# A change to a kernel

A Trainium2 kernel in Tile. Each change is traced through the code before it is run; then its result is given, and at the end why.

## The inputs

From the reference program:

~~~python
D_MODEL = 1024
BATCH = 1
SEQ = 512
DEPTH = 2
N_MIXERS = 4
RMS_EPS = 1e-6
LN_EPS = 1e-5
NEG_INF = -1e30
BIG = 1e9
D_FF = -(-8 * D_MODEL // (3 * 256)) * 256
CONV_WIDTH = 31
NSA_HEAD_DIM = 64
NSA_HEADS = D_MODEL // NSA_HEAD_DIM
NSA_KV_GROUPS = 4
NSA_CMP_BLOCK = 32
NSA_CMP_STRIDE = 16
NSA_SLC_BLOCK = 64
NSA_TOP_N = 16
NSA_LOCAL_BLOCKS = 2
NSA_WINDOW = 512
NSA_Q_CHUNK = 32
NSA_PROJ = NSA_HEADS * NSA_HEAD_DIM + 6 * NSA_KV_GROUPS * NSA_HEAD_DIM + 3 * NSA_HEADS
ROPE_THETA = 500000.0
ROPE_DIMS = NSA_HEAD_DIM // 4
S5_GROUP = 16
S5_STATE = 64
S5_N_GROUPS = D_MODEL // S5_GROUP
POOL_WINDOWS = (2, 4, 8, 16)
POOL_GROUP = D_MODEL // len(POOL_WINDOWS)
kernel_name = 'hybrid_conv_nsa_s5_pool_trunk'
~~~

The reference program's inputs, by name, type and shape:

~~~text
x: float32 [1, 512, 1024]
positions: int32 [512]
norm_mix: float32 [2, 1024]
norm_ffn: float32 [2, 1024]
ffn_w_in: float32 [2, 1024, 5632]
ffn_w_out: float32 [2, 2816, 1024]
conv_w_in: float32 [1, 1024, 2048]
conv_b_in: float32 [1, 2048]
conv_w_dw: float32 [1, 31, 1024]
conv_b_dw: float32 [1, 1024]
conv_ln_g: float32 [1, 1024]
conv_ln_b: float32 [1, 1024]
conv_w_out: float32 [1, 1024, 1024]
nsa_w_in: float32 [1, 1024, 2608]
nsa_q_gain: float32 [1, 64]
nsa_k_gain: float32 [1, 3, 64]
nsa_cmp_pos: float32 [1, 2, 32, 64]
nsa_cmp_w1: float32 [1, 2, 2048, 64]
nsa_cmp_b1: float32 [1, 2, 64]
nsa_cmp_w2: float32 [1, 2, 64, 64]
nsa_w_out: float32 [1, 1024, 1024]
s5_lam_re: float32 [0, 64, 64]
s5_lam_im: float32 [0, 64, 64]
s5_log_step: float32 [0, 64]
s5_b_re: float32 [0, 64, 64, 16]
s5_b_im: float32 [0, 64, 64, 16]
s5_c_re: float32 [0, 64, 16, 64]
s5_c_im: float32 [0, 64, 16, 64]
s5_d: float32 [0, 1024]
s5_w_glu: float32 [0, 1024, 2048]
s5_b_glu: float32 [0, 2048]
pool_w: float32 [0, 4, 256, 256]
pool_scale: float32 [0, 1024]
~~~

## The kernel

This version passes the check below. Parts that the changes do not touch are left out, as marked.

~~~python
import math
from contextlib import ExitStack
import numpy as np
import concourse.bass as bass
import concourse.tile as tile
from concourse import mybir
from concourse._compat import with_exitstack
F32 = mybir.dt.float32
F32R = mybir.dt.float32r
BF16 = mybir.dt.bfloat16
I32 = mybir.dt.int32
AF = mybir.ActivationFunctionType
ALU = mybir.AluOpType
AX = mybir.AxisListType
PSUM = bass.MemoryType.PSUM
P = 128
T = 512
D = 1024
NK = 8
FF = 2816
NF = 22
DH = 64
TAPS = 31
NCMP = 31
NEG = -1e30
RMS_EPS = 1e-6
LN_EPS = 1e-5
SCALE = DH ** -0.5
V_NM0, V_NF0, V_NM1, V_NF1 = 0, 8, 16, 24
V_BA, V_BG, V_BDW, V_LNG, V_LNB = 32, 40, 48, 56, 64
V_QG, V_KG, V_CB = 72, 73, 76
V_INVF, V_SGN, V_ISR, V_NISR = 78, 79, 80, 81
NVEC = 82
C_ID = 0
C_CADD = 128
C_CMUL = C_CADD + 256
NCST = C_CMUL + 128
N_MASK = 0
N_VM = 128
N_SEL = N_VM + 256
N_ST = N_SEL + 64
N_E = N_ST + 12
NNSA = N_E + 768
DVE_CONV = (0, 1)
PE_CONV = (2, 3, 4, 5, 6, 7)
LN_ORDER = (0, 1)
BAND_BUFS = 3
LOADED = 3
SPLIT = {7: 2}
EH = 2
TAPS_AT = {2: (2, 4), 3: (3, 5), 4: (3, 5), 5: (3, 5), 6: (7, 3, 3), 7: (4, 6, 3), 8: (4, 2)}
NLN = len(LN_ORDER)
PH_B = 48
NPH = PH_B + 8 * len(PE_CONV)
WARM0 = 10
WARMS = {"t": 8, "r": 9}
SUM_V = (0, 3)
QV_ORDER = (0, 1, 2, 3, 4, 5, 6, 7, 8, 9)
VW = (304, 256)
NSA_HOOKS = ("", "", "a", "b", "", "", "", "lc")
BESIDE = {
    2: {"b": "vc w"},
    3: {"b": "r0 r1 w"},
    4: {"b": "r2 w", 3: "m1 h1"},
    5: {"b": "r3 w i1 f0", 3: "s0123", 5: "y0 e0"},
    6: {"b": "r4 w f1", 4: "s45 ak", 5: "y1", 6: "e1", 7: "tk"},
    7: {"b": "ck w", 5: "bk r5"},
    8: {2: "n0 n1 mv w r6", 6: "N2 N3"},
    9: {"b": "x2 x3 d2 w r7", 4: "N4 N5 x4 x5"},
    10: {"b": "r8 w k2 d4", 2: "m0 h0", 4: "s6789 a0", 7: "t0"},
    11: {"b": "c0 w", 5: "b0 r9 i0"},
    12: {1: "q0 q1 w m0q r10", 5: "yc"},
    13: {1: "q2 q3 w r11 k4", 5: "p0", 6: "p1"},
}
# ... lines 75 to 81 stand in the diff
        "P3.1 P3.2  P3.3 P3.4  wd P3.5  w0 -  w1").split()
SQB = 4
Q2B = 4
FFN_H = ((1, 1), (3, 0))
NREG = 5
NST = NF - NREG
NB = 7
EARLY = 4
OPERAND_AT = {0: 0, 2: 1, 3: 2, 4: 3}
OUT_ORDER = [(m, b) for b in range(3) for m in range(2)] + [(m, b) for m in range(2, NK) for b in range(3)]
OUT_N = 256
EDGE = 24
APART = 16
def _two_pi_pieces():
    rest, out = 2.0 * math.pi, []
    for _ in range(4):
        e = math.floor(math.log2(rest))
        q = 2.0 ** (e - 4)
        piece = math.floor(rest / q) * q
        out.append(piece)
        rest -= piece
    out.append(float(np.float32(rest)))
    return out
class Ordered:
    def __init__(self, tc, eng, on):
        self.tc, self.eng, self.on = tc, eng, on
    def __getattr__(self, name):
        f = getattr(self.eng, name)
        def g(*a, **kw):
            z = f(*a, **kw)
            return self.tc.keep_in_program_order(z) if self.on[0] else z
        return g
class Engines:
    def __init__(self, tc, on):
        self.vector, self.scalar, self.tensor = (Ordered(tc, e, on) for e in (tc.nc.vector, tc.nc.scalar, tc.nc.tensor))
        self.gpsimd, self.sync = Ordered(tc, tc.nc.gpsimd, on), tc.nc.sync
@with_exitstack
def trunk(ctx: ExitStack, tc: tile.TileContext, A, out):
    order = [False]
    nc = Engines(tc, order)
    cst = ctx.enter_context(tc.tile_pool(name="cst", bufs=1))
    ctx.enter_context(tc.tile_pool(name="edge", bufs=1, side="right")).tile([P, EDGE], F32, name="edge")
    xp = ctx.enter_context(tc.tile_pool(name="xp", bufs=1))
    wp = ctx.enter_context(tc.tile_pool(name="wp", bufs=3))
    tp = ctx.enter_context(tc.tile_pool(name="tp", bufs=2))
    hx = [ExitStack()]
    hps = [hx[0].enter_context(tc.tile_pool(name="hp", bufs=1, reuse_waits="tile"))]
    cnt = [0]
    def nm(s):
        cnt[0] += 1
        return f"{s}_{cnt[0]}"
    units = []
    def add(name, i, cols):
        units.append((A[name][i], cols))
    for i in range(4):
        add("cw_s", i, 512)
    for i in range(14):
        add("cw_in", i, 1024)
    for i in range(4):
        add("cw_os", i, 1024)
    for i in range(4):
        add("cw_o", i, 1024)
    def add_ffn(l):
        for i in range(4):
            add("fw_s", l * 4 + i, 1024)
        n = 2 * (NREG - 2) + NST
        for i in range(n):
            add("fw_in", l * n + i, 1024)
        for m, b in OUT_ORDER:
            add("fw_o8", l * 16 + m * 2 + b, 1024) if b < 2 else add("fw_o6", l * 8 + m, 768)
    add_ffn(0)
    for i in range(4):
        add("nw_s", i, 1024)
    for i in range(4):
        add("nw_k", i, 1024)
    for z in QV_ORDER:
        if z < 8:
            add("nw_q", z, 1024)
        else:
            w = VW[z - 8]
# ... lines 162 to 231 left out
    cc = cst.tile([P, NCST], F32, name="cc")
    def load_tables():
        for t, n in ((cc, "cc"), (wdw, "wdw"), (ph, "ph")):
            nc.sync.dma_start(t, A[n])
    ident = cc[:, C_ID:C_ID + 128]
# ... lines 237 to 264 left out
    def warm(ps, n, behind=None):
        for _ in range(n):
            after(nc.tensor.matmul(ps.rearrange("p (a b) -> p a b", a=4), zb,
                                   zb[:, None, :].to_broadcast([P, 4, P]), start=True, stop=True), behind)
# ... lines 269 to 299 left out
    def norm_b(r, pool, tag):
        ps2 = pool.tile([P, T], F32, tag=tag, name=nm("rbc"))
        for t in range(4):
            held(nc.tensor.matmul(ps2[:, t * P:(t + 1) * P], r[:, t:t + 1].to_broadcast([P, P]), ident,
# ... lines 304 to 345 left out
    def conv_module():
        acc = new_acc()
        with ExitStack() as cx:
# ... lines 349 to 366 left out
            def make_band(j):
                t = cp.tile([P, 320, 16], F32, tag="bd", bufs=BAND_BUFS, name=f"bd{j}")
                for h in range(0, 320, 40):
                    pe(nc.gpsimd.tensor_tensor(
                        t[:, h:h + 40], i16[:, None, :].to_broadcast([P, 40, 16]),
                        wtab[:, j - LOADED, h:h + 40].unsqueeze(2).to_broadcast([P, 40, 16]), ALU.mult))
# ... lines 373 to 466 left out
            def conv_nb(i):
                j = PE_CONV.index(i)
                nb = cp.tile([P, 8, 64], F32, tag="c", bufs=2, name=f"nb{i}")
                pe(nc.gpsimd.tensor_tensor(
                    nb, ph[:, PH_B + 8 * j:PH_B + 8 * j + 8].unsqueeze(2).to_broadcast([P, 8, 64]),
                    sh["sp"][:, None, :].to_broadcast([P, 8, 64]), ALU.subtract))
# ... lines 473 to 523 left out
            def ln_tok():
# ... lines 525 to 531 left out
                nc.vector.tensor_reduce(st, ps[:, :, :, :, 0].rearrange("p t h e -> p e t h"), AX.X, ALU.add)
            def ln_rows():
                red = ct.tile([P, 64], F32, name="red", bufs=1)
                nc.vector.tensor_reduce(red, sh["G"].rearrange("p g t -> p t g"), AX.X, ALU.add)
# ... lines 536 to 550 left out
                for z, tag in ((rs, "pa"), (mr, "pst")):
                    pb = pa.tile([P, T], F32, tag=tag, name=nm("lnb"), bufs=1)
                    for b in range(4):
                        w = nc.tensor.matmul(by_phase(pb)[:, 2 * b:2 * b + 2], z[:, b:b + 1].to_broadcast([P, P]),
# ... lines 555 to 661 left out
    def ffn(acc, gnext, layer, between=None):
# ... lines 663 to 665 left out
        with ExitStack() as cx:
# ... lines 667 to 715 left out
                b11, b12, b21, b22 = (z[:, i * H:(i + 1) * H] for i in range(4))
                nc.vector.tensor_tensor(zt[:, :T].rearrange("p (a b) -> p a b", a=2),
                                        z[:, :T].rearrange("p (a b) -> p a b", a=2),
                                        z.rearrange("p (a b) -> p a b", a=2)[:, :, H:], ALU.subtract)
                nc.vector.tensor_tensor(zt[:, T:T + H], zt[:, :H], b22, ALU.add)
                nc.vector.tensor_tensor(zt[:, T + H:], b21, zt[:, T:T + H], ALU.subtract)
                h_ = sb.tile([P, NB * H], F32R, tag=f"bh{c}", name=nm("bh"))
                l_ = sb.tile([P, NB * H], F32R, tag=f"bl{c}", name=nm("bl"))
                nc.scalar.activation(h_[:, :H], b11, AF.Copy, scale=-1.0)
                nc.vector.scalar_tensor_tensor(l_[:, :H], b11, -1.0, h_[:, :H], ALU.mult, ALU.subtract)
                for d, e in ((slice(H, 3 * H), z[:, T:]), (slice(3 * H, NB * H), zt)):
                    nc.scalar.activation(h_[:, d], e, AF.Copy)
                    nc.vector.tensor_tensor(l_[:, d], e, h_[:, d], ALU.subtract)
                bh.append(h_)
                bl.append(l_)
            S, S2, raw, part = {}, {}, {}, {}
            def fw_x(n):
                return A["fw_x"][layer * NST + n]
            def s_load(n):
                if n < NST:
                    raw[n] = sw.tile([P, T], F32, tag="r22", bufs=2, name=nm("r22"))
                    nc.sync.dma_start(raw[n], fw_x(n)[:, :T])
            def s_pre(n):
                if n < NST:
                    S[n] = sw.tile([P, 2 * T], F32, tag="S", bufs=3, name=nm("S"))
                    pe(nc.gpsimd.dma_start(S[n], fw_x(n)[:, :2 * T]))
            def s_acc(n):
                if n < NST:
                    pe(nc.gpsimd.dma_start(S[n].rearrange("p (a b) -> p a b", a=2),
                                           fw_x(n)[:, None, 2 * T:].to_broadcast([P, 2, T]), accum_op=ALU.add))
            def s_add(n):
                if n < NST:
                    w = raws[u0 + n]
                    t = S2[n] = sw.tile([P, 2 * T], F32, tag="S2", name=nm("S2"))
                    pe(nc.gpsimd.tensor_tensor(t[:, :T], S[n][:, :T], w[:, :T], ALU.add))
                    pe(nc.gpsimd.tensor_tensor(t[:, T:], t[:, :T], w[:, T:2 * T], ALU.add))
            def s_part(n, key, *of):
                h_ = sw.tile([P, len(of) * T], F32R, tag=key + "h", name=nm("sh"))
                l_ = sw.tile([P, len(of) * T], F32R, tag=key + "l", name=nm("sl"))
                for i, z in enumerate(of):
                    c = slice(i * T, (i + 1) * T)
                    pe(nc.scalar.activation(h_[:, c], z, AF.Copy))
                    pe(nc.vector.tensor_tensor(l_[:, c], z, h_[:, c], ALU.subtract))
                part[n, key] = (h_, l_)
            def s_g1(n):
                if n < NST:
                    s_part(n, "ga", S[n][:, :T], S2[n][:, :T])
            def s_g2(n):
                s_part(n, "gb", S[n][:, T:], S2[n][:, T:])
            def product(ps, w, i, b, first, last):
                wh, wl = w
                for c in range(4):
                    k = slice(i * T + c * P, i * T + (c + 1) * P)
                    t = slice(b * H, (b + 1) * H)
                    for q, (p_, m_) in enumerate(((wh, bh), (wh, bl), (wl, bh))):
                        pe(nc.tensor.matmul(ps[:, :H], p_[:, k], m_[c][:, t], start=first and c == 0 and q == 0,
                                            stop=last and c == 3 and q == 2, skip_group_check=True))
            def copied(ps, tag):
                t = ft.tile([P, H], F32, tag=tag, name=nm(tag))
                pe(nc.scalar.activation(t, ps[:, :H], AF.Copy))
                return t
            def bank():
                return pm.tile([P, T], F32, tag="pm", name=nm("st"))
            def tail(q):
                product(q["a"], part[q["n"], "gc"], 0, 6, False, True)
                def post():
                    y, g = new_y(NREG + q["n"]), q["g"]
                    pe(nc.vector.tensor_tensor(y[:, :H], q["a"][:, :H], g[:, :H], ALU.mult))
                    pe(nc.vector.tensor_tensor(y[:, H:], q["t"], g[:, H:], ALU.mult))
                return post
            def finish(q):
                pe(nc.scalar.activation(q["g"], q["g"], AF.Silu))
                q["t"] = ft.tile([P, H], F32, tag="t22", name=nm("t22"))
                pe(nc.vector.tensor_tensor(q["t"], q["a"][:, :H], q["c5"], ALU.subtract))
            def pair(n, prev):
                q = dict(n=n, a=bank())
                last = n == NST - 1
                w1 = next_w(False)
                product(q["a"], w1, 0, 0, True, True)
                if prev:
# ... lines 796 to 804 stand in the diff
                post = tail(prev) if prev else None
                q["c5"] = copied(q["d"], "c5")
                if post:
                    post()
                w_hi(state["next"])
                w_lo()
                product(q["a"], part[n, "ga"], 1, 5, False, True)
                s_part(n, "gc", raw[n])
                b = bank()
                product(b, w1, 1, 1, True, True)
                c2 = copied(q["a"], "c2")
                s_g1(n + 1)
                if last:
                    product(q["a"], part[n, "gb"], 0, 4, False, True)
                product(q["d"], part[n, "gb"], 1, 2, False, True)
                g = q["g"] = ft.tile([P, T], F32, tag="g", name=nm("g"))
                pe(nc.vector.tensor_tensor(g[:, :H], b[:, :H], c1, ALU.subtract))
                if not last:
                    product(q["a"], part[n, "gb"], 0, 4, False, True)
                pe(nc.vector.tensor_tensor(g[:, H:], q["d"][:, :H], c2, ALU.subtract))
                return q
            act(0, pss[0], pss[1])
            act(1, pss[2], pss[3])
            u0 = state["next"] + 2 * (NREG - 2)
            for n in range(3):
                s_pre(n)
                s_load(n) if n < 2 else None
            for f in range(2, NREG):
                mids = []
                for z in range(2):
                    mids.append(proj_tile(pm, "pm"))
                    i = 2 * (f - 2) + z
                    if i in OPERAND_AT:
                        with tc.high_priority(offset=-120):
                            operand(OPERAND_AT[i])
                    if i < 2:
                        s_acc(i)
                    if i == 2 * (NREG - 2) - 2:
                        s_add(0)
                act(f, *mids)
            hx[0].close()
            hx[0] = ExitStack()
            hps[0] = hx[0].enter_context(tc.tile_pool(name="hp", bufs=1, reuse_waits="tile"))
            w_hi(state["next"])
            w_lo()
            s_g1(0)
            q = None
            for n in range(NST):
                q = pair(n, q)
            pss, w, ws = {0: bank()}, {0: next_w(False)}, {}
            def out_mm(m, fs):
                wh, wl = w[m]
                for f in fs:
                    c = slice(f % 8 * P, (f % 8 + 1) * P)
                    mm3(pss[m], wh[:, c], wl[:, c], ah[f], al[f], f == 0, f == NF - 1)
            def parts(*fs):
                for f in fs:
                    divide(f, fo)
            hold[0] = True
            out_mm(0, range(4))
            w_hi(state["next"])
            w_lo()
            finish(q)
            tail(q)()
            sx.close()
            fo = cx.enter_context(tc.tile_pool(name="fo", bufs=1, side="right", reuse_waits="tile"))
            parts(4, 5, 6, 7)
            pss[1] = bank()
            w[1] = next_w(False)
            out_mm(1, range(4))
            out_mm(0, range(4, 8))
            parts(8, 9, 10, 11)
            w_hi(state["next"])
            w_lo()
            out_mm(1, range(4, 8))
            parts(12, 13, 14, 15)
            w[0] = next_w(False)
            w_hi(state["next"])
            out_mm(0, range(8, 16))
            w_lo()
# ... lines 885 to 935 left out
    def nsa(acc, cosT, sinT, gnext):
# ... lines 937 to 944 left out
        def consts(p):
            z = qk.tile([P, T], F32, tag="q2", name="cn", bufs=Q2B)
            nc.sync.dma_start(z[:, :256], A["cn"][:, N_VM:N_VM + 256])
            ez = [qk.tile([64, T], F32, tag=t, name=nm("cne"), bufs=b) for t, b in (("q2", Q2B), ("sc", 1))]
# ... lines 949 to 970 left out
        def qk_rs(C, a, n):
# ... lines 972 to 977 left out
            def chain():
                b = p.tile([P, 4 * n], F32, tag="qb", name=nm("qb"))
                nc.vector.scalar_tensor_tensor(b.rearrange("p (t n) -> p t n", t=4),
                                               box["ms"].unsqueeze(2).to_broadcast([P, 4, n]), RMS_EPS, pt,
                                               ALU.mult, ALU.add)
                y = rsqrt(p, b, P, 4 * n, "qr")
                nc.vector.tensor_copy(y2[:, :, :, :n], y.rearrange("p (t n) -> p t n", t=4).unsqueeze(2)
                                      .to_broadcast([P, 4, 2, n]))
# ... lines 986 to 1005 left out
        qk = pool(qx, "qk", 1, side="right", reuse_waits="tile")
# ... lines 1007 to 1013 left out
        kr = [qk.tile([P, 16, 2, 32], F32, tag="S", name=f"kr{c}", bufs=3) for c in range(2)]
# ... lines 1015 to 1023 left out
        box = {}
# ... lines 1025 to 1041 left out
        def cmp_move(c):
            kb[c] = qk.tile([P, 8, 2, 66], F32, tag="S", name=f"kb{c}", bufs=3)
# ... lines 1044 to 1088 left out
        def k_move(c):
            k2s = []
            for par in range(2):
                hs = slice(par * 64, par * 64 + 64)
                k2 = qk.tile([P, T], F32, tag="q2", name=nm("k2"), bufs=Q2B)
# ... lines 1094 to 1129 left out
        def cmp_hid_b(c):
            hid, t = box["hid", c]
            nc.vector.tensor_scalar(t, t, 1.0, 0.5, ALU.add, ALU.mult)
            nc.vector.tensor_tensor(hid[:, :, :31], hid[:, :, :31], t, ALU.mult)
        def cmp_k():
            hid = box["hid", 0][0]
            for a in range(2):
                pk = p2.tile([P, DH], F32, tag="p2", name=nm("pk"))
                for par in range(2):
                    hs = slice(par * 64, par * 64 + 64)
                    nc.tensor.matmul(pk[hs, :32], w2[hs, 0, :], hid[hs, a, :], start=True, stop=True)
                kc = ap_.tile([P, 64], F32, name=f"kcb{a}")
                nc.gpsimd.memset(kc, 0.0)
                for par in range(2):
                    nc.vector.tensor_copy(kc[par * 64:par * 64 + 64, par * 32:par * 32 + 32],
                                          pk[par * 64:par * 64 + 64, :32])
                kcb.append(kc)
        def cmp_v1(a):
            h4 = box["h4", a] = kp.tile([P, 4, 32], F32, tag="h4", name=nm("h4"))
            nc.vector.tensor_copy(h4, box["hid", 1][0][:, a:a + 1, :].to_broadcast([P, 4, 32]))
        def cmp_v2(a):
            pks = box["pk", a] = [p2.tile([P, DH], F32, tag="p2", name=nm("pk")) for _ in range(2)]
            for par in range(2):
                hs = slice(par * 64, par * 64 + 64)
                nc.tensor.matmul(pks[par], box["h4", a][hs].rearrange("p r n -> p (r n)"), w2[hs, 1, :],
                                 start=True, stop=True)
        def cmp_v3(a):
            pks = box["pk", a]
            for jj in range(2):
                vm = kp.tile([P, P], F32, tag="vm", name=nm("vm"))
                for par in range(2):
                    b = jj * 128 + par * 64
                    nc.vector.tensor_tensor(vm[:, par * 64:par * 64 + 64], pks[par], C["z"][:, b:b + 64], ALU.mult)
                vch_ = ap_.tile([P, P], F32R, name=f"vch{a}{jj}")
                vcl_ = ap_.tile([P, P], F32R, name=f"vcl{a}{jj}")
                nc.scalar.activation(vch_, vm, AF.Copy)
                nc.vector.tensor_tensor(vcl_, vm, vch_, ALU.subtract)
                vcb[a, jj] = (vch_, vcl_)
        qst, pcT = {}, {}
        def pe(ins):
            return ins if order[0] else tc.keep_in_program_order(ins)
        def q_pair(p):
            a = p // 2
            sc = qk.tile([P, 4, 2, 64], F32, tag="sc", name=nm("sc"), bufs=1)
            def move(jj):
                q = oT[2 * p + jj]
                box["q2", jj] = []
                for par in range(2):
                    hs = slice(par * 64, par * 64 + 64)
                    q2 = qk.tile([P, T], F32, tag="q2", name=nm("q2"), bufs=Q2B)
                    for half in range(2):
                        nc.sync.dma_start(q2[half * 64:half * 64 + 64], q[hs])
                    box["q2", jj].append(q2)
            def stacks(jj):
                j = 2 * p + jj
                S2 = qk.tile([P, 1088], F32R, tag="S", name=nm("St"), bufs=3)
                for par in range(2):
                    ls = slice(64 - par * 64, 128 - par * 64)
                    q2 = box["q2", jj][par]
                    S = S2[:, par * T:par * T + T]
                    if p > 0 and par in STK_P:
                        nc.gpsimd.tensor_copy(S, q2)
                        nc.gpsimd.tensor_tensor(S[ls], q2[ls], S[ls], ALU.subtract)
                    else:
                        nc.scalar.activation(S, q2, AF.Copy)
                        behind(lambda S=S, q2=q2, ls=ls: nc.vector.tensor_tensor(S[ls], q2[ls], S[ls], ALU.subtract))
                    qst[j, par] = S
            def scores(jj):
                q = oT[2 * p + jj]
                ps = p2.tile([P, 4, 64], F32, tag="p2", name=nm("psc"))
                for t in range(4):
                    pe(nc.tensor.matmul(ps[:, t, :], q[:, t * P:(t + 1) * P], kcb[a], start=True, stop=True))
                nc.vector.scalar_tensor_tensor(
                    sc[:, :, jj, :], ps, -1.0,
                    cc[:, C_CADD:C_CADD + 256].rearrange("p (t n) -> p t n", t=4), ALU.mult, ALU.add)
            def soft_a():
                s3 = sc.rearrange("p t j (h n) -> p (t j h) n", h=2)
                m = qk.tile([P, 16 + APART], F32, tag="cm", name=nm("cm"), bufs=1)[:, :16]
                nc.vector.tensor_reduce(m, s3, AX.X, ALU.max)
                nc.vector.tensor_tensor(s3, s3, m.unsqueeze(2).to_broadcast([P, 16, 32]), ALU.subtract)
# ... lines 1210 to 1225 stand in the diff
                nc.vector.tensor_tensor(lv, lv, gv, ALU.mult)
                nc.gpsimd.tensor_tensor(
                    s3, s3, l.unsqueeze(2).to_broadcast([P, 16, 32]), ALU.mult)
            def trans():
                pt = p2.tile([P, T], F32, tag="p2", name=nm("pct"))
                for t in range(4):
                    pe(nc.tensor.transpose(pt[:, t * P:(t + 1) * P], sc[:, t].rearrange("p j n -> p (j n)"), ident))
                ph = q3[1].tile([P, T], F32R, tag="pch", name=nm("pch"))
                pl = q3[1].tile([P, T], F32R, tag="pcl", name=nm("pcl"))
                nc.scalar.activation(ph, pt, AF.Copy)
                behind(lambda: nc.vector.tensor_tensor(pl, pt, ph, ALU.subtract))
                pcT[p] = (ph, pl)
            if p == 0:
                return move, scores, stacks, soft_a, soft_b, soft_c, trans
            return [lambda: (move(0), scores(0)), lambda: (stacks(0), scores(1)), lambda: (move(1), soft_a()),
                    lambda: (stacks(1), soft_b()), soft_c, trans]
        extra, bcs = {}, {}
        def run(z):
            for f in z.split():
                extra[f]()
        def sums(name, cs, n):
            if ("sq", name) not in box:
                box["sq", name] = p2.tile([P, T], F32, tag="O", name=nm("psq"), bufs=1)
            ssq(box["sq", name], [c if name == "k" else (c - 6) % 4 for c in cs], [sqs[c] for c in cs], n)
        def norm_mm(e):
            y = "k" if e < 6 else (e - 6) // 4
            bcs[e] = qk_bcast(e if e < 6 else (e - 6) % 4, box["qy", y])
        def norm_x(e):
            if e < 2:
                nc.vector.tensor_tensor(to_cmp(0, e), seq16(raw[e]), seq16(bcs[e]), ALU.mult)
            else:
                nc.vector.tensor_tensor(raw[e], raw[e], bcs[e], ALU.mult)
        def v_cmp():
            for a in range(2):
                nc.vector.tensor_tensor(to_cmp(1, a), seq16(pss[2 + a]), seq16(R), ALU.mult)
            cmp_move(1)
        extra["vc"] = v_cmp
        extra["w"] = w_lo
        for e in range(14):
            extra[f"r{e}"] = lambda e=e: rope_2(e)
        for c in range(2):
            extra[f"m{c}"] = lambda c=c: cmp_mlp(c)
            extra[f"h{c}"] = lambda c=c: cmp_hid_a(c)
            extra[f"i{c}"] = lambda c=c: cmp_hid_b(c)
            extra[f"f{c}"] = lambda c=c: cmp_v1(c)
            extra[f"y{c}"] = lambda c=c: cmp_v2(c)
            extra[f"e{c}"] = lambda c=c: cmp_v3(c)
        extra["yc"] = cmp_k
        extra["mv"] = lambda: cmp_move(0)
        extra["s0123"] = lambda: sums("k", range(4), 6)
        extra["s45"] = lambda: sums("k", (4, 5), 6)
        extra["s6789"] = lambda: sums(0, range(6, 10), 4)
        extra["sABCD"] = lambda: sums(1, range(10, 14), 4)
        for i, (g, n, scale) in enumerate((("k", 12, 1.0), (0, 8, -SCALE), (1, 8, -SCALE))):
            extra[f"a{g}"] = lambda g=g: box.update({("qa", g): qk_sum(C, box["sq", g])})
            extra[f"t{g}"] = lambda g=g, n=n: box.update({("qc", g): qk_rs(C, box["qa", g], n)})
            extra[f"c{g}"] = lambda g=g: box.update({("qr", g): box["qc", g]()})
            extra[f"b{g}"] = lambda g=g, scale=scale: box.update({("qy", g): qk_bc(C, box["qr", g], scale)})
        for e in range(2):
            extra[f"n{e}"] = lambda e=e: (norm_mm(e), norm_x(e))
        for e in range(2, 6):
            extra[f"N{e}"] = lambda e=e: norm_mm(e)
            extra[f"x{e}"] = lambda e=e: norm_x(e)
            extra[f"d{e}"] = lambda e=e: k_move(e)
            extra[f"k{e}"] = lambda e=e: k_stack(e)
        for j in range(8):
            extra[(f"q{j}", f"n{j}")[j > 3]] = lambda e=j + 6: (norm_mm(e), norm_x(e))
        def first_pair():
            move, scores, stacks, soft_a, soft_b, soft_c, trans = q_pair(0)
            extra.update(p0=lambda: scores(0), p1=lambda: scores(1), st0=lambda: stacks(0), st1=lambda: stacks(1),
                         p2m=lambda: move(1), sa=soft_a, sb=soft_b, sc=soft_c, tr0=trans)
            move(0)
        extra["m0q"] = first_pair
        def evacuate(e, ps, hi=True):
            gain(e, ps)
            if hi:
                w_hi(state["next"] + 1)
            square(e, ps)
        for e in range(2, 14):
            f = BESIDE[e]
            order[0] = True
            if e == 2:
                evacuate(0, pss[0])
                evacuate(1, pss[1])
            else:
                evacuate(e - 1, ps)
            n = state["next"]
            wh, wl = next_w(False)
            ps = px.tile([P, T], F32, tag="px", name=nm("pp"))
            run(f.get("b", ""))
            for k in range(NK):
                if k in f:
                    run(f[k])
                c = slice(k * P, (k + 1) * P)
                mm3(ps, wh[:, c], wl[:, c], hh[k], hl[k], k == 0, k == NK - 1)
            if e == 2:
                rope_1(0)
                rope_1(1)
            else:
                rope_1(e - 1)
        nrt = dummy[:, 4:]
        nc.vector.tensor_scalar(nrt, rt, -1.0, None, ALU.mult)
        vf = {}
        gates = ap_.tile([P, 4, 48], F32, name="gates")
        def v_mm(wn, pst, k0, n, w, hooks):
            wh, wl = wn
            both = w > 256
            for t in range(4):
                run(hooks[t])
                for k in range(k0, k0 + n):
                    c = slice((k - k0) * w, (k - k0 + 1) * w)
                    tk = slice(t * P, (t + 1) * P)
                    st = k == 0 and (both or t % 2 == 0)
                    sp = k == NK - 1 and (both or t % 2 == 1)
                    for o, (l, r) in enumerate(((hh, wh), (hh, wl), (hl, wh))):
                        nc.tensor.matmul(pst[t], l[k][:, tk], r[:, c], start=st and o == 0, stop=sp and o == 2,
                                         skip_group_check=not both)
        def v_evac(hf, pst):
            br = 1 + hf
            z = vf[br] = ap_.tile([P, 4, 256], F32, tag="w1v", name=f"v{br}", bufs=2)
            for t in range(4):
                ps = pst[t]
                r1 = rt[:, t:t + 1]
                if t in EVAC_V[hf]:
                    nc.vector.tensor_scalar(z[:, t], ps[:, :256], r1, None, ALU.mult)
                else:
                    nc.scalar.activation(z[:, t], ps[:, :256], AF.Copy, scale=r1)
                if hf == 0:
                    nc.scalar.activation(gates[:, t], ps[:, 256:], AF.Copy, scale=nrt[:, t:t + 1])
        def v_half(hf, pst, *hooks):
            w = VW[hf]
            for i, (k0, n) in enumerate(((0, 3), (3, 3), (6, 2))):
                wn = next_w(False)
                if hf == 0 or i < 2:
                    w_hi(state["next"])
                v_mm(wn, pst, k0, n, w, hooks[i])
            v_evac(hf, pst)
        def sigm_a():
            g2 = gates.rearrange("p a b -> p (a b)")
            nc.vector.tensor_scalar(g2, g2, 80.0, None, ALU.min)
            nc.scalar.activation(g2, g2, AF.Exp)
        def sigm_b():
# ... lines 1368 to 1373 stand in the diff
        gain(13, ps)
        square(13, ps)
        rope_1(13)
        v_half(0, [pst[i] for i in V_BANK], *V_BESIDE[0])
        ppx.close()
        sx.close()
        ax = ExitStack()
        rw = dict(reuse_waits="tile")
        q3 = [pool(sx, "q3r", 2, side="right", **rw)]
        pS = [pool(ax, "apS", 2, space=PSUM, **rw)]
        pvx = ExitStack()
        pv = pool(pvx, "apv", 1, space=PSUM, **rw)
        def offs(t):
            return P * t * (t + 1) // 2
        def begin(j, par, br):
            U = dict(j=j, par=par, br=br)
            U["P"] = q3[(2 * j + br - 1) % 2].tile([P, 1280], F32, tag="Pm", name=nm("Pm"), bufs=2)
            U["mx"] = qk.tile([P, 4], F32, tag="mx", name=nm("mx"), bufs=4)
            U["sm"] = qk.tile([P, 4], F32, tag="sm", name=nm("sm"), bufs=4)
            return U
        n_s = [0]
        late = []
        def score(U, t):
            j, par, br = U["j"], U["par"], U["br"]
            g = 2 * (j // 4) + par
            stk, ks_, kl = qst[j, par], kst[br, g], klo[br, g]
            w = P * (t + 1)
            n = max(w, 256)
            tq = slice(t * P, (t + 1) * P)
            mx, sm = U["mx"][:, t:t + 1], U["sm"][:, t:t + 1]
            n_s[0] += 1
            ps = pS[len(pS) > 1 and n_s[0] % 3 == 2].tile([P, T], F32, tag="S", name=nm("S"))
            pe(nc.tensor.matmul(ps[:, :n], stk[:, tq], ks_[:, :n], start=True, stop=False))
            pe(nc.tensor.matmul(ps[:, :n], stk[:, tq], kl[:, :n], start=False, stop=True))
            Pt = U["P"][:, offs(t):offs(t) + w]
            nc.vector.tensor_tensor_reduce(Pt, ps[:, :w], mask[:, T - w:], 1.0, 3e38, ALU.add, ALU.min, mx)
            nc.scalar.activation(Pt, Pt, AF.Exp, bias=mx, scale=-1.0, accum_out=sm)
            if t % 2 == 0:
                late.append((U, t))
        def weigh_late():
            if late:
                weigh(*late.pop(0))
        def weigh(U, t):
            j, par, br = U["j"], U["par"], U["br"]
            a, r = divmod(j, 4)
            h = 4 * (2 * a + par) + r
            sm = U["sm"][:, t:t + 2]
            nc.vector.reciprocal(sm, sm)
            for k in (1, 0):
                w = P * (t + k + 1)
                Pt = U["P"][:, offs(t + k):offs(t + k) + w]
                nc.gpsimd.tensor_scalar(Pt, Pt, sm[:, k:k + 1], gates[:, t + k, br * 16 + h:br * 16 + h + 1],
                                        ALU.mult, ALU.mult)
        def flip(parts, tag, eng):
            pt = p2.tile([P, T], F32, tag="p2", name=nm("T"))
            t_ = box["q4"].tile([P, T], F32, tag=tag, name=nm("t"), bufs=2 if tag != "t2" else 1)
            c = 0
            for u, kc in parts:
                n = T - P * kc
                u[kc] = t_[:, c:c + n]
                for t in range(kc, 4):
                    o = offs(t) + P * kc
                    pe(nc.tensor.transpose(pt[:, c:c + P], u["P"][:, o:o + P], ident))
                    c += P
            if eng is nc.vector:
                eng.tensor_copy(t_, pt)
            else:
                eng.activation(t_, pt, AF.Copy)
        ob, outs = {}, []
        def values(Us):
            j, br = Us[0]["j"], Us[0]["br"]
            a = j // 4
            if br == 1:
                ob[j] = (p2, pO)[j % 2].tile([P, T], F32, tag="O", name=nm("O"), bufs=1)
                ph, pl = pcT[j // 2]
                ch, cl = vcb[a, j % 2]
                pe(nc.tensor.matmul(ob[j], ch, ph, start=True, stop=False))
                pe(nc.tensor.matmul(ob[j], ch, pl, start=False, stop=False))
                pe(nc.tensor.matmul(ob[j], cl, ph, start=False, stop=False))
            o = ob[j]
# ... lines 1454 to 1571 left out
def _constants():
# ... lines 1573 to 1585 left out
    for t in range(4):
# ... lines 1587 to 1589 left out
        c[:, C_CMUL + 32 * t:C_CMUL + 32 * t + 32] = ok
# ... lines 1591 to 1604 left out
def _layout(a):
# ... lines 1606 to 1631 left out
    o["cc"], o["cn"], o["i16"], o["ph"] = _constants()
# ... lines 1633 to 1710 left out
~~~

## The check

Each version is built for the chip and then run in the instruction-level simulator with its race detector on. The run must end, and the outputs must be finite and agree with the reference within bounds. A version can fail by a data race, a semaphore race, a deadlock, NaN or inf, wrong values, a read of memory that it has not written, or a refusal by the build. The simulator fills memory that was never written with NaN and refuses most reads of bytes that still belong to an earlier tile. Tile gives a tile its slot at its first write; tiles of one tag take their slots in the order in which the code first writes them, while other ready work may be reordered; a deadlock over slots is found when the kernel is built.

## Change 1, to the kernel above

~~~diff
--- before.py
+++ after.py
@@ -75,7 +75,7 @@
 V_BESIDE = (
     (("w r12", "st0", "p2m", "sABCD a1"), ("w sa sb", "t1", "r13 c1", ""), ("w", "", "", "")),
     (("ga", "w", "s0", "s1 b1"), ("", "s2 s3 w", "gb s4 l", "s5 st1"), ("s6 l", "s7 l", "sc cu", "")))
-EVAC_V = ((1, 3), (1, 3))
+EVAC_V = ((1, 3), ())
 V_BANK = (2, 3, 0, 1)
 STK_P = (0,)
 FILL = ("tr0 P1.0  P1.1 P1.2  P1.3 P1.4  - n4+P1.5+d3  k3+P2.0 n5  P2.1+d5 P2.2  P2.3 P2.4  k5 P2.5  n6 n7+P3.0  "
@@ -796,9 +796,9 @@
                     finish(prev)
                 s_g2(n)
                 s_acc(n + 2)
-                s_pre(n + 3)
                 s_add(n + 1)
                 s_load(n + 2)
+                s_pre(n + 3)
                 q["d"] = bank()
                 product(q["d"], part[n, "ga"], 0, 3, True, True)
                 c1 = copied(q["a"], "c1")
@@ -1210,16 +1210,13 @@
                 sf = sc.rearrange("p t j n -> p (t j n)")
                 behind(lambda: nc.scalar.activation(sf, sf, AF.Exp))
             def soft_b():
-                s5 = sc.rearrange("p t j (h n) -> p t (j h) n", h=2)
-                nc.gpsimd.tensor_tensor(
-                    s5, s5, cc[:, C_CMUL:C_CMUL + 128].rearrange("p (t n) -> p t n", t=4)
-                    .unsqueeze(2).to_broadcast([P, 4, 4, 32]), ALU.mult)
+                s3 = sc.rearrange("p t j (h n) -> p (t j h) n", h=2)
+                l = box["cl"] = qk.tile([P, 16], F32, tag="cl", name=nm("cl"), bufs=1)
+                nc.vector.tensor_reduce(l, s3, AX.X, ALU.add)
+                nc.vector.reciprocal(l, l)
             def soft_c():
                 s3 = sc.rearrange("p t j (h n) -> p (t j h) n", h=2)
-                l = qk.tile([P, 16], F32, tag="cl", name=nm("cl"), bufs=1)
-                nc.vector.tensor_reduce(l, s3, AX.X, ALU.add)
-                nc.vector.tensor_scalar(l, l, 0.5, None, ALU.max)
-                nc.vector.reciprocal(l, l)
+                l = box["cl"]
                 r0 = 2 * (p % 2)
                 gv = gates[:, :, 8 * a:8 * a + 8].rearrange("p t (h r) -> p t r h", h=2)[:, :, r0:r0 + 2, :]
                 lv = l.rearrange("p (t j h) -> p t j h", t=4, j=2)
@@ -1368,6 +1365,8 @@
             g2 = gates.rearrange("p a b -> p (a b)")
             nc.vector.tensor_scalar(g2, g2, 1.0, None, ALU.add)
             nc.vector.reciprocal(g2, g2)
+            some = cc[:, C_CMUL:C_CMUL + 128].rearrange("p (t n) -> p t n", t=4)[:, :, :1]
+            nc.vector.tensor_tensor(gates[:, :, :16], gates[:, :, :16], some.to_broadcast([P, 4, 16]), ALU.mult)
         extra["ga"] = sigm_a
         extra["gb"] = sigm_b
         pst = [px.tile([P, VW[0]], F32, tag="px", name=nm("pv")) for _ in range(4)]
~~~

### Trace

1. The hunks, in order.
 - `EVAC_V` goes from `((1, 3), (1, 3))` to `((1, 3), ())`. It selects the engine per t in `v_evac` (PSUM `pst`, SBUF tag `w1v`).
 - In `pair`, `s_pre(n + 3)` moves behind `s_add(n + 1)` and `s_load(n + 2)` (tags `S`, `S2`, `r22`).
 - `soft_b` loses the GpSimd multiply of `sc` by the `C_CMUL` mask. It gains the row sum and reciprocal, kept in `box["cl"]` (tag `cl`, one slot).
 - `soft_c` loses the sum, the `max` with 0.5 and the reciprocal, and takes `box["cl"]`.
 - `sigm_b` gains a multiply of `gates[:, :, :16]` by column 0 of each 32-wide `C_CMUL` block.

2. `EVAC_V`. With hf = 1, `if t in EVAC_V[hf]` is false for t = 0..3, so all four go to `nc.scalar.activation(z[:, t], ps[:, :256], AF.Copy, scale=r1)`. The hf = 0 trip already issues that form for t = 0 and 2. ACTIVATE computes func(scale*in + bias) with a per-partition scale, as the Trainium skill's ScalarE page states, so the value is still ps*r1. `r1 = rt[:, t:t + 1]` is [128,1], and the output is SBUF fp32. All four slices z[:,0..3] are written once. The `gates` write is under `hf == 0` and stays. Nothing opens here.

3. `s_pre`. Its tag has `bufs=3`, and S[0], S[1], S[2] are written before the loop.
 - Trip n = 0: `s_g2(0)` reads S[0][:, T:], `s_acc(2)` adds into S[2], `s_add(1)` reads S[1] and writes S2[1], `s_load(2)` writes raw[2], and `s_pre(3)` takes the slot of S[0].
 - Readers of S[0] are `s_add(0)`, `s_g1(0)` and `s_g2(0)`, all earlier in the code.
 - A middle trip n = 5: S[8] takes the slot of S[5], whose last reader `s_g2(5)` stands just above.
 - Last trip n = 16 (NST = 17): every one of `s_acc(18)`, `s_pre(19)`, `s_add(17)`, `s_load(18)` fails `n < NST`.

4. Does `s_acc(n + 2)` still follow the plain load of S[n+2]? That load is `s_pre(n + 2)`, issued in trip n-1, or before the loop for S[2]. Moved to the end of its group, it is still in trip n-1. Both name the same tile, so Tile places the completion wait that the accumulating DMA needs. The order holds.

5. Can `s_pre` now stand behind something that waits for it? `raw[n+2]` uses `r22` with two slots, so its DMA waits for raw[n], read later in the same trip by `s_part(n, "gc", raw[n])`. That DMA is `nc.sync.dma_start`, with no `pe(...)`, and `self.sync` is the bare `tc.nc.sync`; `s_pre` is on the Pool queue. Pool order is now s_acc, s_add, s_pre. `s_add(n + 1)` needs S[n+1] as accumulated in trip n-1, `raws[u0 + n + 1]`, and a slot of `S2` whose earlier users are S2[n] or before, last read in `s_g2(n)` above. None needs S[n+3]. No cycle forms; the add is merely no longer behind the pre-load.

6. The `cl` tile. For p = 0, `soft_b` runs at `"w sa sb"` in `v_half(0)`, and `soft_c` at `"sc cu"` in `v_half(1)`. `soft_b` of pair 1 is P1.3 of `FILL`, whose list opens with `tr0`, the transpose step of pair 0 that consumes the result of `soft_c`. Pairs run P1.3, P1.4, then P2.3, P2.4, so the key `box["cl"]` is rewritten only after its reader. With one slot, the P1.3 write waits for the GpSimd read in pair 0's `soft_c`, which is earlier in code. No deadlock and no stale name.

7. The neighbours of the new reduce. `soft_a` gives `sf = exp(sf)` on ScalarE at the same code position as before, and the removed GpSimd multiply was its next user. Now VectorE's `tensor_reduce` reads `sc` and carries that cross-engine wait. The GpSimd multiply in `soft_c` writes `s3` after the reduce has read it, a write-after-read that Tile tracks; it also reads `l` after `reciprocal` and `lv*gv`. The body of `behind` is left out, but the exp call and its user keep their code positions.

8. Values without the mask. `scores` writes -ps + CADD. `soft_a` subtracts the row maximum over 32. Where some block is visible, a hidden one holds about -1e30, exp gives 0, and the sum is at least 1: the old multiply changed nothing, and the old `max` with 0.5 was idle. Column 31 would end at token 527, beyond 511, so it is hidden for every token if the additive mask follows the same rule. The CADD fill is left out; its name and `NEG = -1e30` indicate it.

9. Could a row with no visible block divide by zero or reach inf? All entries are about -1e30; minus their maximum gives 0, exp gives 1 each, the sum is 32, the reciprocal 1/32. Finite. Formerly such a row became 0/0.5 = 0. Now `lv = l * gv`, so it is 0 only if the gate is 0 for that token and head.

10. The gate mask. `some` is [P, 4, 1], element [p, t] = `ok` for block 0 of token 128t + p. Block 0 covers tokens 0..30 plus 31, and visibility is causal by block end, so if any block is visible, block 0 is. Row p = 5, t = 0 gets 0; row p = 100, t = 0 gets 1; t = 3 gets 1 throughout. `gv` reads columns 8a..8a+7 with a = 0..3? The heads are 16 and p runs to 3, so `a = p // 2` is 0 or 1: columns 0..15, exactly those masked. `weigh` reads `br * 16 + h` with br 1 or 2, columns 16..47, untouched.

11. Order and legality of that multiply. `ga` and `gb` both precede `sc` in `V_BESIDE[1]`, so even p = 0 sees masked gates, and later pairs do too. The gates were written at the end of `v_half(0)`. `cc` comes from `load_tables` into the lasting `cst` pool. Operands are fp32 in SBUF from partition 0 on VectorE, in place over equal [P, 4, 16] patterns; the broadcast has step 0 in the last dim only. It is legal.

12. Weighing. Riskiest is the removal of the probability mask: it leaves 1/32 weights in blind rows, and `gates[:, :, :16]` times `some` turns them to 0 before `soft_c` multiplies. The slot moves in `pair` close on `s_g2(n)` standing before `s_pre(n + 3)`. The remaining doubt is the unprinted CADD fill. The forecast is a pass.

Verdict before the run: it passes the check (chance of passing: 88 in 100).

### Result

The version passed the check. It also gave the right result on a Trainium2 chip.

## Why change 1 passed

A near version read memory that it had not written, or went out of bounds:

~~~text
RuntimeError: Attempt to read data for sbuf tensor gates_6569 (id: 892) accessed memory that's potentially conflicting with
  - al_107_2135 (line 688, id: 247)
~~~

From that version to this one:

~~~diff
--- before.py
+++ after.py
@@ -1215,12 +1215,13 @@
                 nc.vector.tensor_reduce(l, s3, AX.X, ALU.add)
                 nc.vector.reciprocal(l, l)
+            def soft_c():
+                s3 = sc.rearrange("p t j (h n) -> p (t j h) n", h=2)
+                l = box["cl"]
                 r0 = 2 * (p % 2)
                 gv = gates[:, :, 8 * a:8 * a + 8].rearrange("p t (h r) -> p t r h", h=2)[:, :, r0:r0 + 2, :]
                 lv = l.rearrange("p (t j h) -> p t j h", t=4, j=2)
                 nc.vector.tensor_tensor(lv, lv, gv, ALU.mult)
-            def soft_c():
-                s3 = sc.rearrange("p t j (h n) -> p (t j h) n", h=2)
                 nc.gpsimd.tensor_tensor(
-                    s3, s3, box["cl"].unsqueeze(2).to_broadcast([P, 16, 32]), ALU.mult)
+                    s3, s3, l.unsqueeze(2).to_broadcast([P, 16, 32]), ALU.mult)
             def trans():
                 pt = p2.tile([P, T], F32, tag="p2", name=nm("pct"))
~~~

The place most easily broken is the gate product for pair 0. The change splits the softmax: `soft_b` now ends with the row sum and reciprocal in `box["cl"]`, and `soft_c` holds the product with `gates`.

`first_pair` registers these as `sb` and `sc`. `V_BESIDE[0]` runs `"w sa sb"` as a hook of `v_half(0)`, while `gates` is first written by `v_evac`, the last call of that same `v_half(0)`. `sc` stands in `"sc cu"`, in the third group of `V_BESIDE[1]`, after `ga` and `gb` have made and masked the gates. So `lv, lv, gv` inside `soft_c` reads finished gates.

The near version had that product in `soft_b`, hence before any write of `gates`. Its message, a read of `gates_6569` conflicting with `al_107_2135`, says the bytes still belonged to an earlier tile. It names no reading instruction; pair 0's product is the likely one, because the moved lines are the only difference. The deciding rule, that a tile must be written in code order before it is read, comes from the check's description and the message; the hook order comes from the code.

The blind rows are kept right by `some.to_broadcast([P, 4, 16])`, which zeroes their gates.

The trace in hindsight. The deciding step is 11: `gates` is written "at the end of `v_half(0)`", and `ga` and `gb` precede `sc`. It did not contrast this with `sb`, which runs earlier, and step 12 ranked the mask removal as riskier.

Recounted: NST = 22 - 5 = 17; S[3] follows S[0] over three slots; block 31 ends at 496 + 31 = 527; the gate columns for a = 0 and 1 are 0 to 15.

Step 8 rests on the unprinted `C_CADD` fill, step 10 on the left-out definition of `ok`, and step 6 on the unprinted walk through `FILL`. The passing run and the right result on the chip settle the doubt over the additive mask for this test's inputs.

To carry over. When a change moves a read between stages that a hook table dispatches, find each stage's position in that table, the first pair's included, and check that the tile's first write comes earlier in code order.
